# A change to a kernel

A Trainium2 kernel in raw Bass. Each change is traced through the code before it is run; then its result is given, and at the end why.

## The inputs

From the reference program:

~~~python
D_MODEL = 1024
BATCH = 1
SEQ = 512
DEPTH = 1
DEC_BATCH = 8
DEC_SEQ = 8
PAST_LEN = 1024
PAGE_SIZE = 128
GLA_HEADS = 4
GLA_DK = 64
GLA_DV = 128
GLA_GATE_RANK = 16
GLA_TAU = 16.0
GLA_CHUNK = 64
NSA_HEADS = 8
NSA_KV_HEADS = 2
NSA_GROUP = NSA_HEADS // NSA_KV_HEADS
NSA_HD = 64
CMP_LEN = 32
CMP_STRIDE = 16
SEL_BLOCK = 64
N_SEL = 8
WINDOW = 512
NSA_QBLOCK = 128
N_EXPERTS = 32
TOP_K = 4
D_EXPERT = 1024
SWIGLU_LIMIT = 7.0
SWIGLU_ALPHA = 1.702
MOE_BLOCK = 128
RMS_EPS = 1e-6
NEG_INF = -1e30
FORCE_SCORE = 1e4
GLA_QK_WIDTH = GLA_HEADS * GLA_DK
GLA_WIDTH = GLA_HEADS * GLA_DV
NSA_WIDTH = NSA_HEADS * NSA_HD
NSA_KV_WIDTH = 2 * NSA_KV_HEADS * NSA_HD
IN_SPLITS = (GLA_QK_WIDTH, GLA_QK_WIDTH, GLA_WIDTH, GLA_WIDTH, GLA_GATE_RANK,
             NSA_WIDTH, NSA_KV_WIDTH, NSA_KV_WIDTH, NSA_KV_WIDTH, 3 * NSA_HEADS)
D_IN = sum(IN_SPLITS)
MIX_WIDTH = GLA_WIDTH + NSA_WIDTH
kernel_name = "hymba_gla_nsa_moe_adaln_step"
~~~

The reference program's inputs, by name, type and shape:

~~~text
x_prompt: float32 [1, 512, 1024]
x_sample: float32 [8, 8, 1024]
c_prompt: float32 [1, 1024]
c_sample: float32 [8, 1024]
cache_cmp: float32 [1, 80, 128, 2, 2, 64]
cache_sel: float32 [1, 80, 128, 2, 2, 64]
state_win: float32 [1, 8, 512, 2, 2, 64]
state_gla: float32 [1, 8, 4, 64, 128]
page_table: int32 [8, 8]
w_ada: float32 [1, 1024, 6144]
b_ada: float32 [1, 6144]
g_mix: float32 [1, 1024]
g_ffn: float32 [1, 1024]
w_in: float32 [1, 1024, 2856]
w_a2: float32 [1, 16, 256]
b_a: float32 [1, 256]
g_gla: float32 [1, 128]
phi_pe: float32 [1, 2, 32, 64]
phi_w: float32 [1, 2, 2048, 64]
w_out: float32 [1, 1024, 1024]
w_router: float32 [1, 1024, 32]
b_router: float32 [1, 32]
w_gate: float32 [1, 32, 1024, 1024]
b_gate: float32 [1, 32, 1024]
w_up: float32 [1, 32, 1024, 1024]
b_up: float32 [1, 32, 1024]
w_down: float32 [1, 32, 1024, 1024]
b_down: float32 [1, 32, 1024]
g_final: float32 [1024]
~~~

## The kernel

This version passes the check below. Parts that the changes do not touch are left out, as marked.

~~~python
from contextlib import ExitStack
import numpy as np
import concourse.bass as bass
from concourse import mybir
F32 = mybir.dt.float32
F32R = mybir.dt.float32r
BF16 = mybir.dt.bfloat16
I32 = mybir.dt.int32
U32 = mybir.dt.uint32
ALU = mybir.AluOpType
ACT = mybir.ActivationFunctionType
AX = mybir.AxisListType
P = 128
# ... lines 14 to 16 left out
NSEQ, TS = 8, 8
# ... lines 18 to 20 left out
ST = NT - 1
PAST, PAGE = 1024, 128
GH, DK, DV, GRANK, CHUNK = 4, 64, 128, 16, 64
KVH, GRP, HD = 2, 4, 64
# ... lines 25 to 37 left out
DIN = C_NG + 3 * KVH * GRP
# ... lines 39 to 44 left out
def constants():
    p = np.arange(P)[:, None]
    cols, parts, at = {}, [], 0
    def put(name, a):
        nonlocal at
        full = np.zeros((P, a.shape[1]), np.float32)
        full[:a.shape[0]] = a
        cols[name] = (at, a.shape[1])
        parts.append(full)
        at += a.shape[1]
    c = np.arange(P)[None, :]
    put("ident", (p == c).astype(np.float32))
# ... lines 57 to 64 left out
    n_a = at
# ... lines 66 to 70 left out
    put("new_keys", np.concatenate([np.where((tok // TS == 2 * i + b2) & (tok % TS <= t8), 0, NEG)
                                    for i in range(NSEQ // 2)], 1))
    put("win_old", np.where(np.arange(TS)[None, :] > t8, 0, NEG))
    blk = np.arange(NCMP_P)[None, :]
    put("cmp_p", np.concatenate([np.where(blk * GAPS + 2 * GAPS - 1 <= t * P + p, 0, NEG)
                                 for t in range(SEQ // P) for _ in range(KVH)], 1))
    put("seq_of", (p // TS == np.arange(NSEQ)[None, :]).astype(np.float32))
    n_b = at - n_a
    pos = np.arange(NTOK)[None, :]
    put("scan", np.broadcast_to(np.where(pos < SEQ, pos % CHUNK != 0, pos % TS != 0), (P, NTOK)).astype(np.float32))
    return cols, np.ascontiguousarray(np.concatenate(parts, 1), np.float32), n_a, n_b
CONST_COLS, CONST_ARRAY, N_CONST_A, N_CONST_B = constants()
class Core:
    def __init__(self, nc, ctx, io):
        self.nc, self.ctx, self.io = nc, ctx, io
        self.arena_at = (nc.sbuf_base + 31) // 32 * 32
        self.arena = ctx.enter_context(nc.sbuf_tensor("arena", [P, ARENA], F32))
        self.psum = ctx.enter_context(nc.psum_tensor("banks", [P, 8, 512], F32))
        self.top = 0
        self.sems, self.carried = [], []
    def sem(self, name, carry=False):
        s = self.nc.alloc_semaphore(name=name)
        (self.carried if carry else self.sems).append(s)
        return s
    def stage_done(self):
        self.nc.clear_and_free_semaphores(self.sems)
        self.sems, self.carried = self.carried, []
        self.nc.all_engine_barrier()
    def named(self, name, at, words):
        return self.nc.alloc_sbuf_tensor_at(name, [P, words], F32, offset=self.arena_at + 4 * at)
    def take(self, words):
        at = self.top
        self.top += (words + 7) // 8 * 8
        return self.arena[:, at:at + words]
    def const(self, name):
        at, n = CONST_COLS[name]
        return self.consts[:, at:at + n]
class Stack:
    def __init__(self, core, at, end, tensor=None):
        self.tensor, self.at, self.end = core.arena if tensor is None else tensor, at, end
    def take(self, words):
        at = self.at
        self.at += (words + 7) // 8 * 8
        assert self.at <= self.end, (self.at, self.end)
        return self.tensor[:, at:at + words]
def linker(engine, sem):
    count = [0]
    def link(ins):
        count[0] += 1
        ins.then_inc(sem, 1)
        engine.wait_ge(sem, count[0])
    return link
# ... lines 123 to 128 stand in the diff
    ident = core.const("ident")
    own = Stack(core, core.z0, ARENA)
    CH = KT * CW
    landing, low, high = (core.named(name, own.at + at * CH, n * CH)
                          for name, at, n in (("w_in_landing", 0, 3), ("w_in_low", 0, 3), ("w_in_high", 3, 2)))
    own.take(3 * CH)
    early = [core.arena[:, own.at + i * 4 * D:own.at + (i + 1) * 4 * D].rearrange("p (k n) -> p k n", k=2) for i in range(4)]
    own.take(2 * CH)
    hTh, hTl = (core.named(name, own.at + i * KT * NTOK, KT * NTOK).rearrange("p (k n) -> p k n", k=KT)
                for i, name in enumerate(("hT_high", "hT_low")))
    own.take(2 * KT * NTOK)
    tmp = own.take(2 * D).rearrange("p (a n) -> p a n", a=2)
    scT = own.take(KT * 9).rearrange("p (k n) -> p k n", k=KT)
    shiftT, scaleT = (core.named(name, own.at + i * KT * 9, KT * 9).rearrange("p (k n) -> p k n", k=KT)
                      for i, name in enumerate(("shift_columns", "scale_columns")))
    own.take(2 * KT * 9)
    gT, stat = own.take(KT), own.take(2 * NT)
    pr = core.proj_flat
    c9, cexp, junk = pr[0:9, 0:D], pr[0:9, D:2 * D], pr[:, 2 * D:3 * D]
    hT = core.named("hT_full", core.pf + 3 * D, KT * NTOK).rearrange("p (k n) -> p k n", k=KT)
    late = [core.arena[:, i * 2 * D:(i + 1) * 2 * D] for i in range(2)]
    wflat = [landing[:, i * CH:(i + 1) * CH] for i in range(3)]
    wchunk = [w.rearrange("p (k n) -> p k n", k=KT) for w in wflat]
    wlow_flat = [low[:, i * CH:(i + 1) * CH] for i in range(3)]
    whigh_flat = [high[:, i * CH:(i + 1) * CH] for i in range(2)]
    wlow, whigh = ([w.rearrange("p (k n) -> p k n", k=KT) for w in flat] for flat in (wlow_flat, whigh_flat))
    w_ada = io["w_ada"].rearrange("a (p k) n -> (a p) k n", k=KT)
    w_in = io["w_in"].rearrange("a (p k) n -> (a p) k n", k=KT)
    STEPS = NCH * NT
    LATE = 2 * KT
    place_of = {NT + 3 * q // 2: q for q in range(LATE)}
    step_of = {q: i for i, q in place_of.items()}
    C_PS, ADA, XT = 0, 1, 4
    s_const, s_c, s_x, s_b, s_g = (core.sem(n) for n in ("const_in", "c_in", "x_in", "b_ada_in", "g_mix_in"))
    s_early = [core.sem(f"ada_early_in{i}") for i in range(4)]
    s_late = [core.sem(f"ada_late_in{i}") for i in range(2)]
    s_win = [core.sem(f"win_in{i}") for i in range(3)]
    s_lateused = core.sem("ada_late_used")
    s_cexp, s_silu, s_cT, s_scT = (core.sem(n) for n in ("c_exp", "c_silu", "cT_ps", "scT_ready"))
    s_mod, s_modcp, s_modT, s_scaled = (core.sem(n) for n in ("mod_ps", "mod_ready", "modT_ps", "modT_ready"))
    s_one, s_rstd, s_xn, s_xT, s_xTa, s_xTd = (core.sem(n) for n in ("sumsq_filled", "rstd_ready", "x_normed", "normedT_ps", "normedT_by_act", "normedT_by_dve"))
    s_full, s_hh, s_hl = (core.sem(n) for n in ("modulated", "modulated_rounded", "modulated_split"))
    s_pj, s_pja, s_pjd = (core.sem(n) for n in ("proj_ps", "proj_by_act", "proj_by_dve"))
    s_wh, s_wl = core.sem("w_in_rounded"), core.sem("w_in_split")
    s_wh0, s_wl0 = core.sem("first_w_in_rounded"), core.sem("first_w_in_split")
    s_dve, s_act = core.sem("dve_p1"), core.sem("act_p1")
    core.s_const = s_const
    core.mod_d = nc.dram_tensor("modulation", [9, 6 * D], F32).ap()
    core.s_modout = core.sem("mod_out", carry=True)
    with nc.Block() as block:
        @block.sync
        def _(sp):
# ... lines 181 to 193 left out
            sp.dma_start(core.consts, io["consts"][:, 0:N_CONST_A + N_CONST_B]).then_inc(s_const, 16)
# ... lines 195 to 220 left out
        def _(act):
# ... lines 222 to 229 left out
            link(act.activation(stat[:, NT:2 * NT], stat[:, 0:NT], ACT.Ln, scale=1.0 / D, bias=core.const("eps")))
# ... lines 231 to 256 left out
        def _(dve):
# ... lines 258 to 266 left out
            def columns(t):
# ... lines 268 to 270 left out
            for t, (t0, n) in enumerate(TILES):
# ... lines 272 to 275 left out
                if t >= 1:
                    columns(t - 1)
            columns(NT - 1)
# ... lines 279 to 338 left out
        def _(pe):
# ... lines 340 to 342 left out
            for kt in range(KT):
                last = pe.transpose(ps[:, C_PS, kt * 9:kt * 9 + 9], cv[:, kt, :], ident[0:9, 0:9])
            last.then_inc(s_cT, 1)
            for t, (t0, n) in enumerate(TILES):
# ... lines 347 to 351 left out
                for kt in range(KT):
                    last = pe.transpose(ps[:, XT + 2 * (t % 2) + kt // 4, (kt % 4) * n:(kt % 4) * n + n], xv[:, kt, :],
                                        ident[0:n, 0:n])
# ... lines 355 to 368 left out
            for n in range(4):
# ... lines 370 to 372 left out
                for kt in range(KT):
                    last = pe.matmul(ps[64 * (n % 2):64 * (n % 2) + 64, XT + n, kt * 9:kt * 9 + 9], mv[:, kt, :],
                                     ident[rows, 32 * n:32 * n + 9], start=True, stop=True)
# ... lines 376 to 407 left out
def gla(core):
    nc, io, ps = core.nc, core.io, core.psum
    proj, feat, mix = core.proj, core.feat, core.mix
    ident = core.const("ident")
    own = Stack(core, core.z0, core.z1 - 2 * DV - NSEQ * 2 * DV)
    CH = SEQ // CHUNK
# ... lines 414 to 428 left out
    maskp = core.const("gla_p").bitcast(I32)
    masks = core.const("gla_s").bitcast(I32)
# ... lines 431 to 441 left out
    core.s_kvout = core.sem("kv_stored", carry=True)
    core.n_kvout = 0
    def queries(bank, t0, n, h, e):
        q = ps[64 * e:64 * e + 64, bank, :].rearrange("p (i n) -> p i n", i=4)
        return feat[64 * h:64 * h + 64, QN + e:QN + GRP:2, t0:t0 + n], q[:, 2 * h:2 * h + 2, 0:n]
    KEYS = [(4, 0, 0), (4, 1, 0), (6, 0, 1), (6, 1, 1), (5, 0, 2)]
    def keys_at(t):
        bank, i, _ = KEYS[t]
        return ps[:, bank, 256 * i:256 * i + 256].rearrange("p (j n) -> p j n", j=2)
    def att_at(t, e):
        bank, i = (e + 2 * (t // 2), t % 2) if t < ST else (4 + e, 0)
        n = TILES[t][1]
        return ps[0:n, bank, 256 * i:256 * i + 2 * n].rearrange("p (j n) -> p j n", j=2)
    def kt_at(t):
        bank, i = (6 + t // 2, t % 2) if t < ST else (4, 0)
        return ps[0:TILES[t][1], bank, 256 * i:256 * i + 256]
    def update_at(c):
        bank = (6 if c < CH // 2 else 0) + c % 2
        i = c % (CH // 2) // 2
        return ps[:, bank, 256 * i:256 * i + 256].rearrange("p (j v) -> p j v", j=2)
    def update_b_at(b):
        bank = (6 if b < NSEQ // 2 else 0) + b % (NSEQ // 2) // 2
        return ps[:, bank, 256 * (b % 2):256 * (b % 2) + 256].rearrange("p (j v) -> p j v", j=2)
    def out_at(t, e):
        bank, i = (2 + 2 * (t // 2) + e, t % 2) if t < ST else (4 + e, 0)
        return ps[0:TILES[t][1], bank, 256 * i:256 * i + 256].rearrange("p (j v) -> p j v", j=2)
    half = [slice(0, 64), slice(64, 128)]
    with nc.Block() as block:
        @block.sync
        def _(sp):
# ... lines 472 to 475 left out
            sp.dma_start(scan, io["consts"][:, N_CONST_A + N_CONST_B:]).then_inc(s_in, 16)
# ... lines 477 to 521 left out
        def _(pe):
            for t, (t0, n) in enumerate(TILES):
                at = ps[0:GRANK, 6, t0:t0 + n] if t < ST else ps[0:GRANK, 7, 0:n]
                pe.transpose(at, proj[0:n, t, C_GA:C_GA + GRANK], ident[0:n, 0:n]).then_inc(s_ga, 1)
            def features(t):
# ... lines 527 to 530 left out
                for i in range(4):
                    last = pe.transpose(ps[:, 2 * (t % 2), i * P:i * P + n], pj[:, C_NQ + i * P:C_NQ + (i + 1) * P],
                                        ident[0:n, 0:n])
# ... lines 534 to 536 left out
                for i, c in enumerate((C_KS, C_KW, C_GQ, C_GQ + P)):
                    last = pe.transpose(ps[:, 2 * (t % 2) + 1, i * P:i * P + n], pj[:, c:c + P], ident[0:n, 0:n])
# ... lines 539 to 541 left out
                for j in range(2):
                    last = pe.transpose(keys_at(t)[:, j, 0:n], pj[:, C_GK + j * P:C_GK + (j + 1) * P], ident[0:n, 0:n])
# ... lines 544 to 557 left out
            for t in (ST, 0, 1, 2, 3):
                t0, n = TILES[t]
                for j in range(2):
                    last = pe.transpose(kt_at(t)[:, j * P:(j + 1) * P], kend[:, j, t0:t0 + n], ident)
# ... lines 562 to 640 left out
        def _(act):
# ... lines 642 to 654 left out
            act.activation(e1, e1, ACT.Ln, bias=core.const("one")).then_inc(s_l, 1)
# ... lines 656 to 673 left out
            for b in range(NSEQ):
                last = act.activation(kb[0:64, b, :], kt[0:64, ST, :], ACT.Copy, scale=core.const("seq_of")[0:64, b:b + 1])
# ... lines 676 to 687 left out
        def _(dve):
# ... lines 689 to 694 left out
            def move_keys(t0, n, count):
                bank = KEYS[t0][0]
                dve.wait_ge(s_fc, count)
                if n == 2:
                    dst = feat[:, GKF:GKF + 2, t0 * P:(t0 + 2) * P].rearrange("p j (t n) -> p t j n", t=2)
                    dve.tensor_copy(dst, ps[:, bank, :].rearrange("p (t j n) -> p t j n", t=2, j=2)).then_inc(s_fcd, 1)
# ... lines 701 to 800 left out
            for i in range(2):
                bank = (6, 0)[i]
                dve.wait_ge(s_ub, i + 1)
                s = ss[:, 4 * i:4 * i + 4]
                u = ps[:, bank:bank + 2, :].rearrange("p a (b j v) -> p (a b) j v", b=2, j=2)
# ... lines 806 to 809 left out
NTILE = NSEQ * PAST // (2 * PAGE)
# ... lines 811 to 813 left out
    core.phi = own.take(2 * GAPS * P).rearrange("p (c l n) -> p c l n", c=2, l=GAPS)
    early = own.take(SLOTS // 2 * 512).rearrange("p (u n) -> p u n", u=SLOTS // 2)
    core.pages = [early[:, i, :] for i in range(SLOTS // 2)]
    core.pe_in = own.take(P)
    core.page_no = own.take(64).bitcast(I32)
    core.r4 = own.take(2 * GH * NT).rearrange("p (a t h) -> p a t h", a=2, t=NT)
    core.s_phi, core.s_pageno = (core.sem(n, carry=True) for n in ("phi_in", "page_numbers_in"))
    core.s_page = [[core.sem(f"page_in{i}_{u}", carry=True) for u in range(2)] for i in range(SLOTS)]
# ... lines 822 to 828 left out
def compress(core):
    nc, io, ps = core.nc, core.io, core.psum
    proj, ident = core.proj, core.const("ident")
    own = Stack(core, core.z0, core.z1)
    NB = NCMP_S
    core.kc = own.take((NSEQ + 1) * NB).rearrange("p (s n) -> p s n", n=NB)
    core.vc = own.take((NSEQ + 1) * P).rearrange("p (s n) -> p s n", n=P)
    kc, vc = core.kc, core.vc
    core.z_att = own.at
    phi, pe_in = core.phi, core.pe_in
    late = own.take(SLOTS // 2 * 512).rearrange("p (u n) -> p u n", u=SLOTS // 2)
    core.pages = pages = core.pages + [late[:, i, :] for i in range(SLOTS // 2)]
    HALF = NSEQ // 2
# ... lines 842 to 852 left out
    LAST = number[("v", HALF)]
# ... lines 854 to 857 left out
    def evacuate(eng, n, copy):
# ... lines 859 to 865 left out
        if kind == "tile":
# ... lines 867 to 869 left out
            at = (i % (NTILE // 2)) * n0
            return copy(kvT[:, :, at:at + n0, :], src.rearrange("p (c n l) -> p c n l", c=2, l=GAPS))
# ... lines 872 to 878 left out
    with nc.Block() as block:
        @block.sync
        def _(sp):
            for i0 in range(SLOTS // 2, NTILE, 4):
                for i, page in page_numbers(core, sp, 0, range(i0, i0 + 4)):
                    if i >= SLOTS:
                        sp.wait_ge(s_tr, number[("tile", i - SLOTS)] + 1)
                    load_page(core, sp, 0, i, page)
            sp.wait_ge(core.s_kvout, core.n_kvout)
            sp.wait_ge(core.s_state_out, 32)
        @block.gpsimd
        def _(pool):
            for i0 in range(SLOTS // 2, NTILE, 4):
                for i, page in page_numbers(core, pool, 1, range(i0, i0 + 4)):
                    if i >= SLOTS:
                        pool.wait_ge(s_tr, number[("tile", i - SLOTS)] + 1)
                    load_page(core, pool, 1, i, page)
        @block.tensor
        def _(pe):
            def turn(n):
                kind, i = ROUNDS[n]
                if n >= 4:
                    evacuated(pe, n - 4)
                out = ps[:, n % 4, :]
                if kind == "prompt":
                    for t in range(ST):
                        last = pe.transpose(out[:, t * P:(t + 1) * P], proj[:, t, C_KC + i * P:C_KC + (i + 1) * P], ident)
                elif kind == "pe":
                    pe.wait_ge(core.s_phi, 160)
                    last = pe.transpose(out[:, 0:2 * CL], pe_in[0:2 * CL, :], ident[0:2 * CL, 0:2 * CL])
                elif kind == "tile":
                    for u in range(2):
                        pe.wait_ge(core.s_page[i % SLOTS][u], 16 * (i // SLOTS + 1))
                        for c in range(2):
                            last = pe.transpose(out[:, c * 256 + u * P:c * 256 + (u + 1) * P],
                                                pages[i % SLOTS][:, 256 * u + c * P:256 * u + (c + 1) * P], ident)
                else:
                    pe.wait_ge(s_vt, {0: 1, NSEQ: 2, HALF: 3}[i])
                    seqs, nb = (1, NCMP_P) if i == NSEQ else (HALF, NCMP_S)
                    for s in range(seqs):
                        last = pe.transpose(out[0:nb, s * P:(s + 1) * P], vT[:, i + s, 0:nb], ident)
                last.then_inc(s_tr, 1)
            def accumulate(half, upto):
                pe.wait_ge(s_tra, (upto + 1) // 2)
                pe.wait_ge(s_trd, upto // 2)
                for c in range(2):
                    for l in range(GAPS):
                        for h in range(KVH):
                            if half == 1 and l == 0:
                                pe.wait_ge(s_whole, 2 * c + h + 1)
                            rows = slice(64 * h, 64 * h + 64)
                            last = pe.matmul(ps[:, 4 + 2 * c + h, 0:subs(half)], phi[rows, c, l, :],
                                             kvT[rows, c, 0:subs(half), l],
                                             start=(l == 0), stop=(l == GAPS - 1))
# ... lines 933 to 944 stand in the diff
                return act.activation(o, s, ACT.Copy)
            def move_half(half):
                n = subs(half)
                for g in range(4):
                    c, h = divmod(g, 2)
                    act.wait_ge(s_acc, 4 * half + g + 1)
                    if half == 1:
                        act.wait_ge(s_whole, 4)
                    to, of = slice(64 * h, 64 * h + 64), slice(64 * (1 - h), 64 * (1 - h) + 64)
                    act.activation(part[to, c, 0:n], ps[of, 4 + g, 0:n], ACT.Copy).then_inc(s_part, 1)
            def finish(half):
                for c, dst in enumerate((kc, vT)):
                    act.wait_ge(s_whole, 4 * half + 2 * c + 2)
                    if half == 0 and c == 0:
                        act.wait_ge(s_whole, 4)
                    pe_bias = whole[:, 0, c, SUB_PE:SUB_PE + 1]
                    out = dst[:, HALF * half:HALF * (half + 1), 0:NCMP_S]
                    blocks = whole[:, half, c, 0:HALF * SUBS].rearrange("p (s n) -> p s n", n=SUBS)[:, :, 0:NCMP_S]
                    act.activation(out, blocks, ACT.Identity, bias=pe_bias).then_inc(s_vt if c else s_kc, 1)
                    if half == 0:
                        act.activation(dst[:, NSEQ, 0:NCMP_P], whole[:, 0, c, SUB_P:SUB_P + NCMP_P], ACT.Identity,
                                       bias=pe_bias).then_inc(s_vt if c else s_kc, 1)
            for n in range(0, FIRST, 2):
                evacuate(act, n, copy).then_inc(s_tra, 1)
                if n == 6:
                    rs = r4[:, 1].rearrange("p t h -> p (t h)")
                    act.wait_ge(s_ssq, 1)
                    act.activation(rs, r4[:, 0].rearrange("p t h -> p (t h)"), ACT.Ln, scale=1.0 / DV, bias=core.const("eps")
                                   ).then_inc(s_ln, 1)
                    act.wait_ge(s_ln, 1)
                    act.activation(rs, rs, ACT.Exp, scale=-0.5).then_inc(s_rs, 1)
            move_half(0)
            finish(0)
            for n in range(FIRST + FIRST % 2, LAST, 2):
                evacuate(act, n, copy).then_inc(s_tra, 1)
            move_half(1)
            finish(1)
            if LAST % 2 == 0:
                evacuate(act, LAST, copy).then_inc(s_tra, 1)
        @block.vector
        def _(dve):
            def add_halves(half):
                n = subs(half)
                for g in range(4):
                    c, h = divmod(g, 2)
                    dve.wait_ge(s_part, 4 * half + g + 1)
                    rows = slice(64 * h, 64 * h + 64)
                    dve.tensor_tensor(whole[rows, half, c, 0:n - 1], ps[rows, 4 + g, h:n - 1 + h],
                                      part[rows, c, 1 - h:n - h], ALU.add).then_inc(s_whole, 1)
            def finish_mix(t):
                n = TILES[t][1]
                o = mix[0:n, t, 0:512]
# ... lines 997 to 1013 left out
            for n in range(FIRST + 1 - FIRST % 2, LAST, 2):
                evacuate(dve, n, dve.tensor_copy).then_inc(s_trd, 1)
            add_halves(1)
            if LAST % 2 == 1:
                evacuate(dve, LAST, dve.tensor_copy).then_inc(s_trd, 1)
# ... lines 1019 to 1021 left out
    core.z_past = core.z1 - 4 * PAST // PAGE * 256 - 64
    top = Stack(core, core.z_past, core.z1)
    core.table = top.take(64).bitcast(I32)
    core.sel = top.take(4 * PAST // PAGE * 256).rearrange("p (u k n) -> p u k n", u=4, k=PAST // PAGE)
    core.win = core.proj[:, 0:ST, 0:SEQ // P * 256].rearrange("p u (k n) -> p u k n", k=SEQ // P)
    core.s_table = core.sem("table2_in", carry=True)
    more = core.feat.rearrange("p i n -> p (i n)")[:, GQF * NTOK:GQF * NTOK + 2 * SEQ // P * 256]
    core.more_win = more.rearrange("p (u k n) -> p u k n", u=2, k=SEQ // P)
    core.s_sel = [core.sem(f"sel_in{i}", carry=True) for i in range(HELD)]
    core.s_win = [core.sem(f"old_win_in{i}", carry=True) for i in range(HELD)]
# ... lines 1032 to 1049 left out
def prompt_attention(core):
    nc, io, ps = core.nc, core.io, core.psum
    proj, feat, mix, ident, kc, vc = core.proj, core.feat, core.mix, core.const("ident"), core.kc, core.vc
    past_buffers(core)
    own = Stack(core, core.z_att, core.z_past)
    core.gates = own.take(NT * 24).rearrange("p (t n) -> p t n", t=NT)
    core.identb = own.take(P // 2).bitcast(BF16)
    core.maskb = own.take((P + 256 + 8 + 8 * NCMP_P) // 2).bitcast(BF16)
    core.z_samp = own.at
# ... lines 1059 to 1070 left out
    NU = (SEQ // P) * GRP
    SC = HD ** -0.5
    NR = 5
    BACK, TURN, OUT, CMP = 4, 5, 7, 3 * P
# ... lines 1075 to 1079 left out
    s_o, s_oc, s_back, s_ou = (core.sem(n) for n in ("poT_ps", "poT_copied", "po_ps", "po_used"))
    s_dve = core.sem("dve_p4")
    def keys_of(u):
        return (u // GRP + 1) * P
# ... lines 1084 to 1096 left out
    with nc.Block() as block:
# ... lines 1098 to 1113 left out
        def _(act):
# ... lines 1115 to 1118 left out
            def exp_cmp(u):
                act.wait_ge(s_mc, u + 1)
                for h in range(KVH):
                    last = act.activation(pc[:, u % 2, h, :], ps[:, BACK, CMP + h * NCMP_P:CMP + (h + 1) * NCMP_P], ACT.Exp,
# ... lines 1123 to 1132 left out
            def copy_out(u):
                act.wait_ge(s_o, u + 1)
                copy(oT, ps[:, OUT, 0:3 * P].rearrange("p (b n) -> p b n", b=3)).then_inc(s_oc, 1)
# ... lines 1136 to 1149 left out
        def _(dve):
# ... lines 1151 to 1155 left out
            dve.tensor_copy(identb, ident)
            at = 0
            for name in ("causal", "new_keys", "win_old", "cmp_p"):
                m = core.const(name)
                dve.tensor_copy(maskb[:, at:at + m.shape[1]], m)
                at += m.shape[1]
            for h in range(2):
                here, there = slice(64 * h, 64 * h + 64), slice(64 * (1 - h), 64 * (1 - h) + 64)
                dve.tensor_copy(identx[here], ident[there])
                last = dve.tensor_copy(causalx[here], core.const("causal")[there])
# ... lines 1166 to 1168 left out
            def max_cmp(u):
# ... lines 1170 to 1173 left out
                link(dve.tensor_reduce(m, ps[:, BACK, CMP:CMP + KVH * NCMP_P].rearrange("p (h n) -> p h n", h=KVH), AX.X, ALU.max))
# ... lines 1175 to 1182 left out
            def factors(u):
                t, g = divmod(u, GRP)
# ... lines 1185 to 1189 left out
                gv = gates[:, t, :].rearrange("p (h g b) -> p b h g", h=KVH, g=GRP)[:, :, :, g]
                cv = c.rearrange("p (b h) -> p b h", h=KVH)
                link(dve.tensor_tensor(cv, cv, gv, ALU.mult))
            def finish(u):
                t, g = divmod(u, GRP)
# ... lines 1195 to 1198 left out
                dst = mix[:, t, 512:1024].rearrange("p (h g d) -> p g h d", h=KVH, g=GRP)[:, g]
# ... lines 1200 to 1220 left out
        def _(pe):
            cmp_at = P + 256 + 8
            def query(u, rows=slice(0, P)):
                t, g = divmod(u, GRP)
                return feat[rows, QN + g, t * P:(t + 1) * P]
            def score_cmp(u):
                t = u // GRP
# ... lines 1228 to 1231 left out
                out = ps[:, BACK, CMP:CMP + KVH * NCMP_P]
                pe.matmul(out, query(u), kzc, start=True, stop=False)
                pe.matmul(out, identb, maskb[:, cmp_at + t * 2 * NCMP_P:cmp_at + (t + 1) * 2 * NCMP_P],
                          start=False, stop=True).then_inc(s_scc, 1)
            def scores(u, b):
                nk = keys_of(u)
                if u >= 1:
                    pe.wait_ge(s_p[b], u)
                half = [slice(0, 64), slice(64, 128)]
                for h in range(KVH):
                    pe.matmul(ps[:, 2 * b + h, 0:nk], query(u, half[h]), feat[half[h], (KSF, KWF)[b], 0:nk],
                              start=True, stop=False)
                for i in range(2):
                    for h in range(KVH):
                        eye, mask = (identb, maskb[:, 0:P]) if i == h else (identx, causalx)
                        last = pe.matmul(ps[:, 2 * b + h, nk - P:nk], eye[half[h], :], mask[half[h], :],
                                         start=False, stop=(i == 1))
                last.then_inc(s_sc[b], 1)
            def to_key_major(u, r):
                k = NR * u + r
                if k >= 2:
                    moved(pe, k - 2)
                if r == 0:
                    pe.wait_ge(s_pc, u + 1)
                    for h in range(KVH):
                        last = pe.transpose(ps[0:NCMP_P, TURN + k % 2, h * P:(h + 1) * P], pc[:, u % 2, h, :], ident)
                else:
                    b, h = divmod(r - 1, KVH)
                    pe.wait_ge(s_p[b], u + 1)
                    for kb in range(u // GRP + 1):
                        last = pe.transpose(ps[:, TURN + k % 2, kb * P:(kb + 1) * P],
                                            pp[:, u % 2, b, h, kb * P:(kb + 1) * P], ident)
                last.then_inc(s_pt, 1)
            def values(u):
                if u >= 1:
                    pe.wait_ge(s_oc, u)
                nb = u // GRP + 1
                moved(pe, NR * u)
                for h in range(KVH):
                    pe.matmul(ps[64 * h:64 * h + 64, OUT, 0:P], vc[0:NCMP_P, NSEQ, h * HD:(h + 1) * HD], pTc[0:NCMP_P, h, :],
                              start=True, stop=True)
                for b in range(2):
                    moved(pe, NR * u + 2 * b + 1)
                    moved(pe, NR * u + 2 * b + 2)
                    c0 = (C_KS, C_KW)[b] + P
                    for kb in range(nb):
                        for h in range(KVH):
                            last = pe.matmul(ps[64 * h:64 * h + 64, OUT, (1 + b) * P:(2 + b) * P],
                                             proj[:, kb, c0 + h * HD:c0 + (h + 1) * HD], pT[:, b, h, kb * P:(kb + 1) * P],
                                             start=(kb == 0), stop=(kb == nb - 1))
                last.then_inc(s_o, 1)
            def back(u):
                pe.wait_ge(s_oc, u + 1)
                pe.wait_ge(s_pc, min(u + 3, NU))
                if u >= 1:
                    pe.wait_ge(s_ou, u)
# ... lines 1288 to 1293 stand in the diff
            scores(0, 1)
            for u in range(NU):
# ... lines 1296 to 1301 stand in the diff
                if u + 1 < NU:
                    scores(u + 1, 1)
                if u >= 1:
                    back(u - 1)
                values(u)
            back(NU - 1)
def sample_attention(core):
    nc, io, ps = core.nc, core.io, core.psum
    proj, feat, mix, ident, kc, vc = core.proj, core.feat, core.mix, core.const("ident"), core.kc, core.vc
    gates, identb, maskb = core.gates, core.identb, core.maskb
    own = Stack(core, core.z_samp, core.z1 - 4 * PAST // PAGE * 256 - 64)
    low = Stack(core, 0, core.z_consts)
    s_vin, s_win = core.s_sel, core.s_win
    NP, R = PAST // PAGE, NSEQ * TS
    NWT = SEQ // P
    NKS, NKW = PAST + R, SEQ + R
    NU, SC = NSEQ // 2, HD ** -0.5
    qs = own.take(NSEQ * 64).rearrange("p (b n) -> p b n", b=NSEQ)
    grow = own.take(NU * 3).rearrange("p (i b) -> p i b", b=3)
    kTs = [stack.take(2 * PAST).rearrange("p (s n) -> p s n", s=2) for stack in (own, low)]
    kTw = [stack.take(2 * SEQ).rearrange("p (s n) -> p s n", s=2) for stack in (own, low)]
    ss = [low.take(NKS) for _ in range(2)]
    ws = [low.take(NKW) for _ in range(2)]
    fresh = own.take(NU * 2 * R).rearrange("p (i b n) -> p i b n", i=NU, b=2)
    pc = own.take(NU * 64).rearrange("p (i n) -> p i n", i=NU)
    pT = own.take(16 * P).rearrange("p (k n) -> p k n", k=16)
    im, sc, sc2, bm = (own.take(NU * 16).rearrange("p (i n) -> p i n", i=NU) for _ in range(4))
    v8 = own.take(NU * 8).rearrange("p (i n) -> p i n", i=NU)
    mxc, suc, coc = (own.take(NU) for _ in range(3))
    mx, su, co = (own.take(NU * 2).rearrange("p (i b) -> p i b", b=2) for _ in range(3))
    res = feat[:, GAF, 0:2 * P].rearrange("p (u n) -> p u n", u=2)
    core.nsa_d = nsa_d = nc.dram_tensor("nsa_rows", [KVH, GRP, NSEQ, TS, HD], F32).ap()
    gate_d = nc.dram_tensor("gate_rows", [R, 24], F32).ap()
    A, W, O, F, T0 = 0, 2, 3, 4, 5
    CMP, IMP = 0, 3 * P
    rounds = [("k", 0, r) for r in range(6)] + [("k", 1, r) for r in range(6)]
    for i in range(NU):
        rounds += [("p", i, r) for r in range(4)]
        if i + 2 < NU:
            rounds += [("k", i + 2, r) for r in range(6)]
    LATE = HELD // 2
    number = {x: n for n, x in enumerate(rounds)}
    s_zero, s_q, s_gd, s_gr = (core.sem(n) for n in ("qs_zeroed", "qs_ready", "gates_out", "gate_rows_in"))
    s_tr, s_ea, s_ed = core.sem("tr_ps"), core.sem("tr_by_act"), core.sem("tr_by_dve")
    s_cs, s_mc, s_ec, s_fs, s_fc = (core.sem(n) for n in ("cmp_scores", "cmp_max", "cmp_exp", "fresh_scores", "fresh_copied"))
    s_im, s_imp = core.sem("imp_rows"), core.sem("imp_ps")
    s_sc, s_wc, s_taken = core.sem("scores_ps"), core.sem("win_copied"), core.sem("scores_masked")
    s_ms, s_mw, s_es, s_ew = (core.sem(n) for n in ("sel_max", "win_max", "sel_exp", "win_exp"))
    s_pv, s_res = (core.sem(n) for n in ("pv_ps", "res_ready"))
    core.s_rout = s_rout = [core.sem(f"res_out{u}", carry=True) for u in range(2)]
    s_dve = core.sem("dve_p5")
    def evacuate(eng, n, copy):
        kind, i, r = rounds[n]
# ... lines 1355 to 1366 left out
    with nc.Block() as block:
# ... lines 1368 to 1396 left out
        def _(act):
# ... lines 1398 to 1404 left out
            def window(i):
# ... lines 1406 to 1408 left out
                copy(ws[i % 2][:, 0:SEQ], ps[:, W, :]).then_inc(s_wc, 1)
# ... lines 1410 to 1416 left out
            copy(fresh, ps[:, F, :].rearrange("p (i b n) -> p i b n", i=NU, b=2)).then_inc(s_fc, 1)
            act.wait_ge(s_mc, 1)
            act.wait_ge(s_zero, 2)
            for i in range(NU):
                last = act.activation(pc[:, i, 0:NCMP_S], ps[:, O, CMP + i * NCMP_S:CMP + (i + 1) * NCMP_S], ACT.Exp, scale=SC,
# ... lines 1422 to 1436 left out
        def _(dve):
# ... lines 1438 to 1462 left out
            for h in range(KVH):
                rows = slice(64 * h, 64 * h + 64)
                for g in range(GRP):
# ... lines 1466 to 1469 left out
            link(dve.tensor_reduce(mxc, ps[:, O, CMP:CMP + NU * NCMP_S].rearrange("p (i n) -> p i n", i=NU), AX.X, ALU.max))
# ... lines 1471 to 1516 left out
        @block.tensor
        def _(pe):
            def take_bank(n):
                if n >= 3:
                    m = n - 3
                    pe.wait_ge(s_ea if by_act(m) else s_ed, sum(by_act(x) == by_act(m) for x in range(m + 1)))
            def evacuated(n):
                pe.wait_ge(s_ea, sum(by_act(x) for x in range(n + 1)))
                pe.wait_ge(s_ed, sum(not by_act(x) for x in range(n + 1)))
            def rows(i, s, bank, a, b, rhs, start, stop):
                return pe.matmul(ps[64 * s:64 * s + 64, bank, a:b], qs[:, 2 * i + s, :], rhs, start=start, stop=stop)
            def keys(i):
                for r in range(6):
                    n = number[("k", i, r)]
                    s, q = divmod(r, 3)
                    b = 2 * i + s
                    if q == 0:
                        pe.wait_ge(s_vin[b % HELD], 16 * NP * (b // HELD + 1))
                    if q == 2:
                        pe.wait_ge(s_win[b % HELD], 16 * (b // HELD + 1))
                    take_bank(n)
                    for k in range(4):
                        src = past_page(core, b, 4 * q + k)[:, 0:P] if q < 2 else past_window(core, b)[:, k, 0:P]
                        last = pe.transpose(ps[:, T0 + n % 3, k * P:(k + 1) * P], src, ident)
                    last.then_inc(s_tr, 1)
            def scores(i):
                evacuated(number[("k", i, 5)])
                if i > 0:
                    pe.wait_ge(s_taken, i)
                    pe.wait_ge(s_wc, i)
                for s in range(2):
                    rows(i, s, W, 0, SEQ, kTw[i % 2][:, s, :], True, False)
                pe.matmul(ps[:, W, 0:TS], identb, maskb[:, P + 256:P + 256 + TS], start=False, stop=True)
                for half in range(2):
                    for s in range(2):
                        last = rows(i, s, A + half, 0, 512, kTs[i % 2][:, s, half * 512:(half + 1) * 512], True, True)
                last.then_inc(s_sc, 1)
            def turn_weights(i):
                for r in range(4):
                    n = number[("p", i, r)]
                    if r == 0:
                        pe.wait_ge(s_es, i + 1)
                        pe.wait_ge(s_ew, i + 1)
                    take_bank(n)
                    if r == 0 and i > 0:
                        pe.wait_ge(s_pv, i)
                    s, w = ss[i % 2], ws[i % 2]
                    srcs = {0: [s[:, k * P:(k + 1) * P] for k in range(4)],
                            1: [s[:, k * P:(k + 1) * P] for k in range(4, 8)],
                            2: [s[:, PAST:NKS], w[:, SEQ:NKW], pc[:, i, :]],
                            3: [w[:, k * P:(k + 1) * P] for k in range(4)]}[r]
                    for k, src in enumerate(srcs):
# ... lines 1569 to 1574 stand in the diff
                def group(br, terms):
                    for k, (w, v) in enumerate(terms):
                        for s in range(2):
                            c = slice(64 * s, 64 * s + 64)
                            last = pe.matmul(ps[c, O, br * P:(br + 1) * P], w[:, c], v[s], start=(k == 0),
                                             stop=(k == len(terms) - 1))
                    return last
                two = range(2)
                group(0, [(pT[0:NCMP_S, 10], [vc[0:NCMP_S, 2 * i + s, :] for s in two])])
                group(1, [(pT[:, k], [past_page(core, 2 * i + s, k)[:, P:256] for s in two]) for k in range(NP)]
# ... lines 1585 to 1590 stand in the diff
                    last = rows(i, s, O, CMP + i * NCMP_S, CMP + (i + 1) * NCMP_S, kc[:, 2 * i + s, :], True, True)
            last.then_inc(s_cs, 1)
            for i in range(NU):
                for b, slot in enumerate((KSF, KWF)):
                    a = (2 * i + b) * R
                    for s in range(2):
                        rows(i, s, F, a, a + R, feat[:, slot, SEQ:NTOK], True, False)
                    last = pe.matmul(ps[:, F, a:a + R], identb, maskb[:, P + 64 * i:P + 64 * i + R], start=False, stop=True)
            last.then_inc(s_fs, 1)
            keys(0)
            scores(0)
            keys(1)
# ... lines 1603 to 1613 stand in the diff
                    keys(i + 2)
def routing_tables(core):
    words = 3 * 512
    own = Stack(core, 0, words, core.named("routing", core.z_consts - words, words))
    core.xg = own.take(D)
    core.row_of, core.weight_of = own.take(NSLOT).bitcast(I32), own.take(NSLOT)
    core.tokens, core.none = own.take(1).bitcast(I32), own.take(1).bitcast(I32)
    core.blocks = own.take(NSLOT + 5).bitcast(I32)
    core.eye, core.unit = own.take(P), own.take(1)
    core.s_xg = core.sem("rows_gathered", carry=True)
def write_table(core, dve, link, k0, k1, bank):
    src = core.psum[:, bank, 0:2 * (k1 - k0)].rearrange("p (w k) -> p w k", w=2)
    dve.tensor_scalar(core.tabf[:, k0:k1], src[:, 0, :], float(AWAY), None, ALU.add)
    link(dve.tensor_copy(core.weight_of[:, k0:k1], src[:, 1, :]))
    return dve.tensor_copy(core.row_of[:, k0:k1], core.tabf[:, k0:k1])
def gather_rows(core, pool):
    pool.indirect_dma_start(core.xg, None, core.h2_d, bass.IndirectOffsetOnAxis(ap=core.tokens.bitcast(U32), axis=0),
                            bounds_check=NTOK - 1, oob_is_err=False).then_inc(core.s_xg, 16)
def output_and_router(core):
    nc, io, ps = core.nc, core.io, core.psum
    x, mix, ident = core.x, core.mix, core.const("ident")
    routing_tables(core)
    own = Stack(core, core.pf, core.z1)
    core.gate2 = own.take(2 * D).rearrange("p (w n) -> p w n", w=2)
    core.z_moe = own.at
    mixT = own.take(KT * NTOK).rearrange("p (k n) -> p k n", k=KT)
    wout = own.take(KT * D).rearrange("p (k n) -> p k n", k=KT)
    gate2 = core.gate2
    core.w, core.mats, core.s_w = expert_weights(core)
    late = Stack(core, core.z_late, ARENA - N_SPLIT)
    core.at_row = at_row = late.take(NT * TOPK * P).rearrange("p (t j r) -> p t j r", t=NT, j=TOPK)
    core.at_over = at_over = late.take(NT * TOPK * 2 * OVER).rearrange("p (t j w k) -> p t j w k", t=NT, j=TOPK, w=2)
    core.tabf = late.take(NSLOT)
    own.end = core.z_late
    wt, wn = (own.take(NT * TOPK).rearrange("p (t j) -> p t j", t=NT) for _ in range(2))
    wr = own.take(KT * NE).rearrange("p (k n) -> p k n", k=KT)
    gffn, br, junk = own.take(D), own.take(NE), own.take(D)
    h2 = own.take(2 * D).rearrange("p (u n) -> p u n", u=2)
    own = Stack(core, late.at, core.z1)
    ex = own.take(6 * D).rearrange("p (w v n) -> p w v n", w=2, v=3)
    h2T = own.take(KT * P).rearrange("p (k n) -> p k n", k=KT)
    stat = own.take(2 * NT)
    lg = own.take(NT * NE).rearrange("p (t e) -> p t e", t=NT)
    v8 = own.take(NT * 8).rearrange("p (t e) -> p t e", t=NT)
    i8 = own.take(NT * 8).bitcast(U32).rearrange("p (t e) -> p t e", t=NT)
    i8f = own.take(NT * TOPK).rearrange("p (t e) -> p t e", t=NT)
    nv0, wsum = own.take(NT), own.take(NT)
    oh = own.take(NT * TOPK * NE).rearrange("p (t j e) -> p t j e", t=NT, j=TOPK)
    selb = own.take(NT * NE // 2).bitcast(BF16).rearrange("p (t e) -> p t e", t=NT)
    beforeb, onesb = own.take(P // 2).bitcast(BF16), own.take(P // 2).bitcast(BF16)
    cnt, nover, oend, ostart, ones = (own.take(NE) for _ in range(5))
    pick = own.take(TOPK * NE).rearrange("p (j e) -> p j e", j=TOPK)
# ... lines 1666 to 1677 left out
    core.h2_d = nc.dram_tensor("h2_rows", [NTOK, D], F32).ap()
    core.ffn_d = nc.dram_tensor("ffn_rows", [NTOK, D], F32).ap()
    core.bias_d = nc.dram_tensor("bias_parts", [NE, 3, 3 * D], BF16).ap()
# ... lines 1681 to 1691 left out
    with nc.Block() as block:
# ... lines 1693 to 1758 left out
        def _(pe):
            def to_feature_major(src, n, bank):
                v = src.rearrange("s (p k) -> s k p", k=KT)
                for kt in range(KT):
                    last = pe.transpose(ps[:, bank + kt // 4, (kt % 4) * n:(kt % 4) * n + n], v[:, kt, :], ident[0:n, 0:n])
# ... lines 1764 to 1840 left out
        def _(act):
# ... lines 1842 to 1846 left out
            def preload():
                link(act.activation(dummy, core.const("one"), ACT.Ln))
# ... lines 1849 to 1859 left out
            for t, (t0, n) in enumerate(TILES):
# ... lines 1861 to 1864 left out
                link(act.activation(stat[0:n, NT + t:NT + t + 1], stat[0:n, t:t + 1], ACT.Ln,
                                    scale=1.0 / D, bias=core.const("eps")[0:n, :]))
# ... lines 1867 to 1875 left out
        def _(dve):
            link = linker(dve, s_dve)
            link(dve.memset(ones, 1.0))
            dve.tensor_copy(beforeb, core.const("before"))
            dve.tensor_copy(onesb, bcast(core.const("one")[:, 0], 1, P)).then_inc(s_wb, 1)
            dve.tensor_copy(ek[:, 0:NE], core.const("iota_e"))
            dve.tensor_copy(core.eye, ident)
            dve.tensor_copy(core.unit, core.const("one"))
# ... lines 1884 to 1896 left out
            def choose(t):
# ... lines 1898 to 1905 left out
                link(dve.tensor_tensor(oh[0:n, t], bcast(core.const("iota_e")[0:n, :], 1, TOPK), bcast(i8f[0:n, t, :], 2, NE),
# ... lines 1907 to 1922 left out
            def place(t):
# ... lines 1924 to 1929 left out
                dve.tensor_scalar(tok4[0:n], low4[0:n], core.const("token")[0:n, t:t + 1], None, ALU.mult)
# ... lines 1931 to 1934 left out
                dve.tensor_tensor(at_row[0:n, t], bcast(core.const("iota_p")[0:n, :], 1, TOPK), bcast(r, 2, P), ALU.is_equal
# ... lines 1936 to 1976 left out
            link(dve.tensor_tensor(cmpk[one], bcast(oend[one, :], 1, OVER), bcast(core.const("iota_k")[one, 0:OVER], 2, NE),
# ... lines 1978 to 1988 left out
            link(dve.tensor_tensor(at_over[:, :, :, 0, :], bcast(bcast(core.const("iota_k")[:, 0:OVER], 1, TOPK), 1, NT),
# ... lines 1990 to 1992 left out
            dve.tensor_tensor(at_over[:, :, :, 0, :], at_over[:, :, :, 0, :],
                              bcast(bcast(core.const("token"), 2, TOPK), 3, OVER), ALU.mult)
# ... lines 1995 to 2002 left out
    core.moe = Stack(core, 0, words, core.named("expert_buffers", core.z_moe, words))
    w = core.moe.take(LANDING * QK * D).rearrange("p (s k n) -> p s k n", s=LANDING, k=QK)
    core.moe.end = LANDING * QK * D + 5 * D
    core.z_late = core.z_moe + core.moe.end
# ... lines 2007 to 2013 left out
def experts(core):
    nc, ps = core.nc, core.psum
# ... lines 2016 to 2022 left out
    ident, one = core.eye, core.unit
# ... lines 2024 to 2054 left out
    with nc.Block() as block:
# ... lines 2056 to 2138 left out
        def _(pe):
            nb, nb1, nb2, _ = used_blocks(pe)
            def start_with_bias(m, n, bank):
                pe.wait_ge(s_bias[m], 32 * n)
                for c in range(2):
                    r0 = bias_row(m, c)
                    pe.matmul(ps[:, bank + c, :], ones[r0:r0 + 3, :], bias[r0:r0 + 3, m // 2, :], start=True, stop=False)
            def product(m, xs, bank, before):
                for q in range(4):
                    j = 4 * m + q
                    pe.wait_ge(s_rest, before + q + 1)
                    for i in range(QK):
# ... lines 2151 to 2155 left out
                        for x, wt, c in terms:
                            last = pe.matmul(ps[:, bank + c, :], x[:, kt * P:(kt + 1) * P].bitcast(F32R), wt.bitcast(F32R),
                                             start=False, stop=(kt == KT - 1 and x is xs[1]))
                    last.then_inc(s_used, 1)
            def turn(src, sem):
                v = src.rearrange("s (p k) -> s k p", k=KT)
                for kt in range(KT):
                    last = pe.transpose(ps[:, TB + kt // 4, (kt % 4) * P:(kt % 4 + 1) * P], v[:, kt, :], ident)
# ... lines 2164 to 2277 left out
        def _(dve):
# ... lines 2279 to 2313 left out
            def step(k, prev, last=False):
                at = first_of(prev)
                for j in range(4, 7):
                    rest_part(j, prev)
                read_gate(k, at + 4)
# ... lines 2319 to 2325 left out
                activations(k, at + 8)
# ... lines 2327 to 2337 left out
    core.f = Stack(core, core.z_late, ARENA - N_SPLIT).take(NT * D).rearrange("p (t d) -> p t d", t=NT)
    core.s_f = [core.sem(f"sums_in{t}", carry=True) for t in range(NT)]
def combine(core):
# ... lines 2341 to 2351 left out
    with nc.Block() as block:
# ... lines 2353 to 2361 left out
        def _(act):
            link = linker(act, s_act)
            act.wait_ge(s_one, 1)
            for a, b in GROUPS:
# ... lines 2366 to 2371 left out
                link(act.activation(r, stat[:, a:b], ACT.Ln, scale=1.0 / D, bias=core.const("eps")))
# ... lines 2373 to 2398 left out
def build(nc, io, stages=None):
    with ExitStack() as ctx:
        core = Core(nc, ctx, io)
        core.x = core.take(NT * D).rearrange("p (t d) -> p t d", t=NT)
        core.mod = core.take(3 * 512).rearrange("p (b n) -> p b n", b=3)
        core.z_consts = core.top
        core.consts = core.take(N_CONST_A + N_CONST_B)
        core.pf = core.top
        core.proj_flat = core.take(NT * DIN)
        core.proj = core.proj_flat.rearrange("p (t n) -> p t n", t=NT)
        core.z0, core.z1 = core.top, core.top + ZONE
        mixed = Stack(core, core.z1, ARENA)
        core.mix = mixed.take(NT * D).rearrange("p (t d) -> p t d", t=NT)
        core.feat = mixed.take(NF * NTOK).rearrange("p (i n) -> p i n", i=NF)
# ... lines 2413 to 2415 left out
def kernel(**inputs):
# ... lines 2417 to 2420 left out
    for name in INPUTS:
        a = np.ascontiguousarray(inputs[name])
        arrays["in_" + name] = a
        io[name] = nc.dram_tensor("in_" + name, a.shape, mybir.dt.from_np(a.dtype), kind="ExternalInput").ap()
    arrays["consts"] = CONST_ARRAY
    io["consts"] = nc.dram_tensor("consts", CONST_ARRAY.shape, F32, kind="ExternalInput").ap()
    for i, shape in enumerate(OUTPUTS):
        io[f"out_{i}"] = nc.dram_tensor(f"out_{i}", shape, F32, kind="ExternalOutput").ap()
# ... lines 2429 to 2431 left out
~~~

## The check

Each version is built for the chip and then run in the instruction-level simulator with its race detector on. The run must end, and the outputs must be finite and agree with the reference within bounds. A version can fail by a data race, a semaphore race, a deadlock, NaN or inf, wrong values, a read of memory that it has not written, or a refusal by the build. The simulator fills memory that was never written with NaN and refuses most reads of bytes that still belong to an earlier tile. The race detector takes semaphore waits and drains, with what follows from them, as order. Queue order serves between TensorE's matmuls and transposes, except in the row-tile case below; on another engine it does not order a compute instruction's write after an earlier compute instruction's read, whatever the distance. It also counts as data races, when nothing orders them, two engines on one PSUM bank and 32-partition quadrant, reads included; two matmuls from different row tiles of one tiling mode into one bank and quadrant; and two Pool instructions in which different Q7 cores both read or both write the same 16 partitions, the cores being counted from each operand's start partition. A wait on an engine's compute instruction covers its earlier compute instructions. Most reads of SBUF or PSUM bytes last written under another tensor's name are refused, padding included.

## Change 1, to the kernel above

~~~diff
--- before.py
+++ after.py
@@ -123,6 +123,9 @@
 def bcast(ap, dim, n):
     shape = list(ap.shape)
     return ap.unsqueeze(dim).to_broadcast(shape[:dim] + [n] + shape[dim:])
+def keep_busy(core, pe, bank, n, at=0, columns=256):
+    for _ in range(n):
+        pe.matmul(core.psum[:, bank, at:at + columns], core.const("ident"), core.consts[:, 0:columns], start=True, stop=True)
 def project(core):
     nc, io, ps = core.nc, core.io, core.psum
     mod, proj, x, consts = core.mod, core.proj, core.x, core.consts
@@ -933,12 +936,15 @@
                             if l == GAPS - 1:
                                 last.then_inc(s_acc, 1)
             for n in range(FIRST):
+                if n == 2:
+                    keep_busy(core, pe, 7, 2)
                 turn(n)
             accumulate(0, FIRST)
             for n in range(FIRST, LAST):
                 turn(n)
             accumulate(1, LAST)
             turn(LAST)
+            keep_busy(core, pe, (LAST + 1) % 4, 2)
         @block.scalar
         def _(act):
             def copy(o, s):
@@ -1288,6 +1294,7 @@
                 for b in range(3):
                     last = pe.transpose(ps[:, BACK, b * P:(b + 1) * P], oT[:, b, :], ident)
                 last.then_inc(s_back, 1)
+            keep_busy(core, pe, OUT, 5)
             pe.wait_ge(s_prep, 1)
             score_cmp(0)
             scores(0, 0)
@@ -1296,6 +1303,8 @@
                 if u + 1 < NU:
                     scores(u + 1, 0)
                 for r in range(NR):
+                    if u < 2 * GRP and r == 4:
+                        keep_busy(core, pe, 2, 1)
                     to_key_major(u, r)
                     if r == 1 and u + 1 < NU:
                         score_cmp(u + 1)
@@ -1569,6 +1578,7 @@
                         last = pe.transpose(ps[0:src.shape[1], T0 + n % 3, k * P:(k + 1) * P], src, ident)
                     last.then_inc(s_tr, 1)
             def values(i):
+                keep_busy(core, pe, F, 4)
                 evacuated(number[("p", i, 3)])
                 if i > 0:
                     pe.wait_ge(s_res, i)
@@ -1585,6 +1595,7 @@
                       + [(pT[0:64, 8], [proj[0:64, ST, C_KS + P:C_KS + 256] for s in two])])
                 group(2, [(pT[:, 12 + k], [past_window(core, 2 * i + s)[:, k, P:256] for s in two]) for k in range(NWT)]
                       + [(pT[0:64, 9], [proj[0:64, ST, C_KW + P:C_KW + 256] for s in two])]).then_inc(s_pv, 1)
+            keep_busy(core, pe, W, 4)
             pe.wait_ge(s_q, 1)
             for i in range(NU):
                 for s in range(2):
@@ -1603,11 +1614,13 @@
             pe.wait_ge(s_im, 1)
             pe.matmul(ps[:, O, IMP:IMP + NU * 16], core.const("same_q"), im.rearrange("p i n -> p (i n)"), start=True, stop=True
                       ).then_inc(s_imp, 1)
+            keep_busy(core, pe, F, 9)
             for i in range(NU):
                 if i + 1 < NU:
                     scores(i + 1)
                 turn_weights(i)
                 if i + 2 < LATE:
+                    keep_busy(core, pe, F, 5)
                     keys(i + 2)
                 values(i)
                 if LATE <= i + 2 < NU:
~~~

### Trace

1. The hunks in order.
 - `keep_busy` is new: `n` matmuls, stationary `ident` [128,128], moving `core.consts[:, 0:columns]`, output `ps[:, bank, at:at+256]`, `start=True, stop=True`, no semaphore.
 - `compress`: two on bank 7 before `turn(2)`, and two on bank `(LAST + 1) % 4` after `turn(LAST)`.
 - `prompt_attention`: five on `OUT` = 7 before `s_prep`, and one on bank 2 before `to_key_major(u, 4)` for u < 8.
 - `sample_attention`: four on `F` = 4 at the head of `values(i)`, four on `W` = 2 before `s_q`, nine on `F` after the `s_imp` matmul, and five on `F` before `keys(i + 2)`.

2. Operand legality. K = 128, M = 128 and N = 256 in fp32, so 1 KiB per partition of one 2 KiB bank. TensorE reads both operands from SBUF and writes PSUM. `at` stays 0, so the output is columns 0:256. Legal.

3. Who writes the moved operand? `core.consts` is an arena slice, and `sp.dma_start(core.consts, io["consts"][:, 0:N_CONST_A + N_CONST_B])` writes it under the arena's name in `project`. `ident` was put first, at columns 0:128 of the same slice, and columns 128:256 lie inside the same load (the causal, new-key and cmp masks alone fill far more than 128 columns).
 Could a later stage have overwritten it? `low = Stack(core, 0, core.z_consts)` ends where `consts` begins. `proj_flat` begins after it, and the zone, `feat` and `mix` lie higher. `named("routing", core.z_consts - words, words)` ends at `z_consts` and comes after these stages. So the bytes stay constants, initialised and finite. A product with the identity is finite, and nothing is meant to read it.

4. What does `start=True` destroy? By the Trainium skill's PSUM page, it clears the written-bits of the whole 2 KiB bank on each written quadrant, not just of 256 columns. Every placement therefore has to ask two things: is another engine still reading this bank, and is a group open anywhere in it?

5. `compress`, bank 7 at n == 2. The stage starts after `all_engine_barrier()`. Rounds use `ps[:, n % 4, :]`, banks 0 to 3. Bank 7 is written by `accumulate` as `4 + 2 * c + h` with c = h = 1, first in `accumulate(0, FIRST)`, which follows the loop on the PE queue. ACT reads it in `move_half(0)` only after `s_acc` reaches 4, and DVE after `s_part`. No group is open in it at n = 2, and the first accumulate step has `start=(l == 0)`. The hidden DVE lines cannot be examined, but the printed use of bank 7 is clear.

6. Row tiles there: `accumulate` uses `rows = slice(64 * h, 64 * h + 64)`, a 64-row tile, and `keep_busy` the full array. The stated conflict is for different row tiles of one tiling mode. A full tile is another mode and overlaps both row halves, so queue order serves. The existing `values(u)` in the prompt stage likewise puts a K = NCMP_P product and K = 128 products into bank `OUT`.

7. `compress`, bank `(LAST + 1) % 4` at the end. Its last round was LAST − 3, since (LAST − 3) % 4 equals it. Was it evacuated? `accumulate(1, LAST)` has `pe.wait_ge(s_tra, (upto + 1) // 2)` and `pe.wait_ge(s_trd, upto // 2)`. ACT takes even rounds and DVE odd ones. Rounds 0..LAST−1 hold (LAST+1)//2 even and LAST//2 odd ones, so all of them, LAST−3 included, are covered. For example, LAST = 41 gives 21 even (0..40) and 20 odd. Round LAST itself sits in bank `LAST % 4`, a different bank, so ACT or DVE may evacuate it meanwhile. `add_halves(1)` and `move_half(1)` read banks 4 to 7. No overlap.

8. `prompt_attention`, bank 7 before `s_prep`. The stage opened with a barrier; the only printed writer of `OUT` is `values(u)`, and `copy_out(u)` reads after `s_o` reaches u + 1. The matmuls precede `values(0)` on the PE queue, and every column group in `values` begins with `start=True`. They read `ident` while DVE reads it for `identb`; these two reads of SBUF, by TensorE and DVE, do not conflict.

9. `prompt_attention`, bank 2 at r == 4. Bank 2 is `2 * b + h` with b = 1, h = 0: the window scores of head 0. At u = 0 they were written by `scores(0, 1)` before the loop. Are they still being read when `keep_busy` runs? The r = 3 call gives `b, h = divmod(2, 2)` = (1, 0) and executes `pe.wait_ge(s_p[b], u + 1)`, so `s_p[1]` ≥ 1 already holds at r = 4. The same semaphore at the same value lets `scores(1, 1)` overwrite banks 2 and 3 through `pe.wait_ge(s_p[b], u)` with u = 1. So it must cover both heads' reads.
 For u = 4, r = 3 waits for 5, matching `scores(5, 1)`. For u = 7, the last trip, it waits for 8.

10. Could it spoil the next scores? `scores(u + 1, 1)` comes after the r loop, and its first matmul per bank has `start=True` over 0:nk, before the mask additions with `start=False`. At r = 4 no bank 2 group is open: `scores(u + 1, 0)` touches banks 0 and 1, and `score_cmp` touches `BACK` = 4. Transposes go to 5 and 6.

11. `sample_attention`, `W` before `s_q`. Bank 2 is next written by `scores(0)`: `rows(i, s, W, 0, SEQ, ..., True, False)` for both 64-partition halves, covering all four quadrants with a start flag, then the mask. Readers follow: `copy(ws[i % 2][:, 0:SEQ], ps[:, W, :])`. No reader exists before, and the preceding stage is behind a barrier.

12. `F` is the riskiest. Fresh scores lie in all 512 columns of bank 4, and ACT reads them with `copy(fresh, ps[:, F, :]...)`, raising `s_fc`. PE has no printed wait on `s_fc`. Does anything else order the copy before `keep_busy(core, pe, F, 9)`?
 Immediately ahead stand `pe.wait_ge(s_im, 1)` and the `same_q` matmul on `im`. On ACT the copy comes first, then `act.wait_ge(s_mc, 1)`, then the exps into `pc`. The importance rows `im` are computed on DVE from those compressed probabilities; the DVE lines are left out, but `im` cannot be right without `pc`, and a cross-engine read of `pc` needs a wait on ACT's exps (`s_ec`, "cmp_exp"). A wait on those exps covers ACT's earlier copy. Hence `s_im` ≥ 1 implies that `fresh` is copied. That rests on an inferred DVE wait, the only residual doubt.

13. Other readers of `F`? DVE has `fresh` in SBUF, as the name `s_fc` "fresh_copied" shows, and no printed line reads bank 4 afterwards. The later calls (i = 0 to NU − 1 = 3 in `values`, and before `keys(i + 2)`) all follow the nine on the PE queue. `scores` writes A = 0, 1 and W = 2; O = 3; turns use 5 to 7.

14. Attached increments: `keep_busy` sits between complete instructions everywhere, so each `last.then_inc` still hangs on its own producer. No wait was moved or count changed, so no semaphore or deadlock question arises.

15. Weighing. Each dummy bank is idle at its point: by a barrier (7, 7, W), by `s_tra`/`s_trd` counts (end of `compress`), by `s_p[1]` (bank 2), or by `s_im` through ACT's order (F). The riskiest access is the first write to `F`, closed by `pe.wait_ge(s_im, 1)`. The forecast is a pass.

Verdict before the run: it passes the check (chance of passing: 92 in 100).

### Result

The version passed the check. It also gave the right result on a Trainium2 chip.

## Why change 1 passed

A near version failed with a data race:

~~~text
PsumBankConflict: PSUM bank conflict (core 0): Activation READ(banks) and the earlier PE WRITE(banks) both use PSUM bank 7, partitions 0-31, and nothing orders them: the earlier instruction is PE instruction #1481 and engine Activation is only synchronized with PE instructions through #1468.
Prior Instruction I-5083 :  PE Matmult out=[dt.float32@banks_set+3968:[[4096, 128], [1, 128]]] in=[dt.float32@arena_set+6656:[[53200, 128], [1, 128]], dt.float32@arena_set+6656:[[53200, 128], [1, 128]]] start_tensor_calc=True stop_tensor_calc=True tile_size=(128, 128) tile_position=(0, 0) 
[cut]
~~~

From that version to this one:

~~~diff
--- before.py
+++ after.py
@@ -1304,6 +1304,6 @@
                     scores(u + 1, 0)
                 for r in range(NR):
-                    if 0 < u < 2 * GRP and r >= 1:
-                        keep_busy(core, pe, OUT, 1, CMP, P)
+                    if u < 2 * GRP and r == 4:
+                        keep_busy(core, pe, 2, 1)
                     to_key_major(u, r)
                     if r == 1 and u + 1 < NU:
~~~

The easiest place to break was the dummy matmul inside the prompt loop, because ACT or DVE may still be reading a recently written bank there. This version uses bank 2 at `r == 4`. At r = 3, `divmod(2, 2)` gives b = 1, and `pe.wait_ge(s_p[b], u + 1)` has already run. That is the same wait that lets `scores(u + 1, 1)` overwrite bank 2, and that call starts its group afresh.

The near version wrote `OUT`, columns from `CMP`, at r ≥ 1 for 0 < u < 8. The message's output 3968 is 7·512 + 384, that is, bank 7 at `CMP`. Its reader is likely `copy_out(u - 1)`, which reads `ps[:, OUT, 0:3 * P]`. The columns are disjoint, but the conflict is by bank and quadrant. PE waits on `s_oc` for that copy in `back(u - 1)`, through `pe.wait_ge(s_oc, u + 1)` (value u for that call), or in `values(u)`. Both come after the r loop, and no wait that PE passes before the dummy in the message covers that copy, so nothing ordered the pair.

The deciding rule is in the PSUM page of the Trainium skill and in the message: two engines on one bank and quadrant must be ordered, whatever the columns.

The trace in hindsight. The forecast was right. Step 9 decided it, by finding the wait at r = 3 that frees bank 2 before the dummy at r = 4; step 10 added that no group is open there. Step 12 inferred the order for `F` from left-out DVE lines between ACT's copy and `s_im`. The pass settles that doubt for the checker: the race detector found the copy ordered before the nine matmuls. Step 5 also left hidden DVE lines unexamined for bank 7, and the pass closes that for the checker too.

To carry over. When adding throwaway matmuls to a PE stream, check for each one that a wait already executed covers every other engine's last read of that PSUM bank and quadrant, since choosing unused columns does not help.
